# Two-layer trunk: gated short convolution, causal attention, two FFNs, final norm

A Trainium2 kernel in Tile, and a series of changes to it. Each change is traced through the code, then its result is given.

The kernel streams every weight unit of `PLAN` from `wall` into `raw` tiles with `Q` (unit 1 with `S`), and `split_next` turns each unit into a `hi` part on `S` (on `V` for the first two units) and a `lo` part on `V`. The tags `hi` and `lo` have `SPLITS = 6` slots each, so splitting unit u needs the slots of unit u - 6, which are free once the last matmul on that unit has been issued and done. The matmuls on `E` accumulate three products per weight block in PSUM banks of the tags `a` and `b`, four banks each. `InOrder` chains the instructions of each engine in code order, while Tile adds the data dependencies between engines. `slot` mixes splits with pending generator tasks, so `state["split"]` at each point of the code decides which slots a split waits for.

## The inputs

The reference program's inputs, by name, type and shape:

~~~text
x: float32 [1, 256, 1024]
mix_norm: float32 [2, 1024]
sc_w_in: float32 [1, 1024, 3072]
sc_w_conv: float32 [1, 3, 1024]
sc_w_out: float32 [1, 1024, 1024]
moba_w_qkv: float32 [1, 1024, 3072]
moba_w_o: float32 [1, 1024, 1024]
ffn_norm: float32 [2, 1024]
ffn_w_up: float32 [2, 1024, 5632]
ffn_w_conv: float32 [2, 3, 5632]
ffn_w_down: float32 [2, 2816, 1024]
final_norm: float32 [1024]
~~~

## The kernel

This version passes the check below.

~~~python
from contextlib import ExitStack
from functools import partial
import numpy as np
import concourse.bass as bass
import concourse.tile as tile
from concourse import mybir
from concourse._compat import with_exitstack
F32 = mybir.dt.float32
F32R = mybir.dt.float32r
AF = mybir.ActivationFunctionType
ALU = mybir.AluOpType
P = 128
D = 1024
T = 256
DFF = 2816
NH = 16
HD = 64
ND = D // P
NF = DFF // P
EPS = 1e-6
NEG = -1e30
U = 1024
LAG_MIX = 3
LAG_FFN = 4
NG = 4
GROUPS = 4
LOADS = 4
SPLITS = 6
NBIG = 14
NT = 10
LINE = 128
INPUTS_AT = {0: 0, "out": 0, 1: 0, "down0": 0, 2: 0, "o": 0, 3: 0, "down1": 0}
NPS = 7
def in_turn(w):
    return w.reshape(*w.shape[:-1], -1, 2).swapaxes(-1, -2).reshape(w.shape)
WARM = 7
FIRST = [(0, ((0, 0),)), (0, ((0, 1), (0, 2)))]
FIRST += [(k, tuple((j, i) for i in range(3))) for k, j in ((0, 1), (1, 0), (1, 1))]
FIRST += [(k, tuple((j, i) for j in range(2) for i in range(3))) for k in range(2, ND)]
def weight_plan():
    plan = [("first", n) for n in range(len(FIRST))]
    for j in range(ND):
        if j > 1:
            plan += [("in", 0, 1, j), ("in", 0, 2, j), ("in", 0, 0, j)]
        if j >= LAG_MIX:
            plan.append(("out", 0, j - LAG_MIX))
    plan += [("out", 0, j) for j in range(ND - LAG_MIX, ND)]
    for layer in range(2):
        if layer == 1:
            for g in range(GROUPS):
                plan += [(n, g, half) for n in "qk" for half in range(2)]
                if g in (0, GROUPS - 1):
                    plan += [("v", g // 2, c) for c in range(4)]
            plan += [("o", m) for m in range(ND)]
        for j in range(NF):
            plan += [("up", layer, 0, j), ("up", layer, 1, j)]
            if j >= LAG_FFN:
                plan.append(("down", layer, j - LAG_FFN))
        plan += [("down", layer, j) for j in range(NF - LAG_FFN, NF)]
    return plan
PLAN = weight_plan()
INDEX = {k: i for i, k in enumerate(PLAN)}
NU = len(PLAN)
def weights_at(u, part):
    n = PLAN[u]
    if n[0] == "v" or n[:2] == ("down", 1):
        return 64
    if n[0] == "up" and n[1] == 1 and n[3] > LAG_FFN:
        return 16 if part == "lo" else 48
    second = {"first": n[1] % 2, "in": n[2:3] == (2,), "out": True, "down": False, "up": n[2:3] == (1,)}
    return 16 if second.get(n[0], n[-1] % 2) else 48
WIDTH = [P * len(FIRST[k[1]][1]) if k[0] == "first" else U for k in PLAN]
CHUNKS = [[0, 1, 2, 3, 4], [5, 6], [7, 8], [9, 10]]
while CHUNKS[-1][-1] + 1 < NU:
    _s = CHUNKS[-1][-1] + 1
    CHUNKS.append(list(range(_s, min(_s + 2, NU))))
CHUNK_OF = {u: (c, sum(WIDTH[v] for v in us if v < u)) for c, us in enumerate(CHUNKS) for u in us}
CHUNK_WIDTH = [sum(WIDTH[u] for u in us) for us in CHUNKS]
CHUNK_START = [P * sum(CHUNK_WIDTH[:c]) for c in range(len(CHUNKS))]
class InOrder:
    def __init__(self, tc, engine):
        self.tc, self.engine, self.last = tc, engine, None
    def __getattr__(self, name):
        f = getattr(self.engine, name)
        def call(*args, **kw):
            r = f(*args, **kw)
            if self.last is not None:
                self.tc.add_manual_dep(
                    r.ins,
                    self.last.name,
                    mybir.DependencyInfo(
                        mybir.DependencyClass.NoSync, mybir.DependencyReason.DATA
                    ),
                    reason="issue order",
                )
            self.last = r.ins
            return r
        return call
@with_exitstack
def trunk(ctx: ExitStack, tc: tile.TileContext, x, wall, small, ropes, masks, final, out):
    nc = tc.nc
    V, S, G, E, Q = (
        InOrder(tc, e) for e in (nc.vector, nc.scalar, nc.gpsimd, nc.tensor, nc.sync)
    )
    cp = ctx.enter_context(tc.tile_pool(name="cp", bufs=1))
    wp = ctx.enter_context(tc.tile_pool(name="wp", bufs=LOADS))
    ap_ = ctx.enter_context(tc.tile_pool(name="act", bufs=2))
    pp = ctx.enter_context(tc.tile_pool(name="pp", bufs=4, space=bass.MemoryType.PSUM))
    head = cp.tile([P, NG * ND + 2 * T], F32, name="head")
    gn_c = head[:, : NG * ND]
    xt = [head[:, NG * ND :].rearrange("p (a t) -> p a t", a=2)]
    xt += [cp.tile([P, 2, T], F32, name=f"xt{i}") for i in range(1, 4)]
    sm = cp.tile([P, 3 * ND + 2 * 3 * 2 * NF], F32, name="sm")
    rope = cp.tile([P, 3, T], F32, name="rope")
    mk = cp.tile([P, P + T], F32, name="mk")
    ones = cp.tile([P, P], F32, name="ones")
    eps = cp.tile([P, 80], F32, name="eps")[:, 0:1]
    ones_r = cp.tile([P, P + 80], F32R, name="ones_r")[:, :P]
    def line(pool, w, off=0, dtype=F32, **kw):
        return pool.tile([P, -(-(off + w) // LINE) * LINE], dtype, **kw)[:, off : off + w]
    class Turned:
        def __init__(self, places):
            self.columns = places.rearrange("p a i -> p i a")
            self.places = places
    def by_place(v):
        return v.rearrange("p (i a) -> p a i", a=2)
    def turned(**kw):
        return Turned(ap_.tile([P, T], F32R, **kw).rearrange("p (a i) -> p a i", a=2))
    def gain(i, m):
        return gn_c[:, i * ND + m : i * ND + m + 1]
    def mix_tap(t, j):
        o = t * ND + j
        return sm[:, o : o + 1]
    def ffn_tap(layer, t, half, j):
        o = 3 * ND + ((layer * 3 + t) * 2 + half) * NF + j
        return sm[:, o : o + 1]
    state = {"dma": 0, "split": 0}
    raw, hi, lo = {}, {}, {}
    def load_chunk(queue=None):
        c = state["dma"]
        state["dma"] += 1
        w = CHUNK_WIDTH[c]
        raw[c] = wp.tile([P, w], F32, name=f"raw{c}", tag="raw", bufs=LOADS)
        if queue is None:
            load_part(Q, c, 0, w)
    def load_part(queue, c, a, b):
        s = CHUNK_START[c]
        src = wall[s : s + P * CHUNK_WIDTH[c]].rearrange("(p f) -> p f", p=P)
        queue.dma_start(raw[c][:, a:b], src[:, a:b])
    def load_unit(queue, u):
        c, o = CHUNK_OF[u]
        load_part(queue, c, o, o + WIDTH[u])
    def load_x(queue, *ks):
        o = NG * ND
        a, b = o + ks[0] * T if ks[0] else 0, o + (ks[-1] + 1) * T
        if ks[-1] < 2:
            dst = head[:, a:b]
        else:
            dst = xt[ks[0] // 2][:, ks[0] % 2 : ks[-1] % 2 + 1, :].rearrange("p a t -> p (a t)")
        queue.dma_start(dst, x[:, a:b])
    def split_next(later=False):
        u = state["split"]
        if u >= NU:
            return
        state["split"] += 1
        c, o = CHUNK_OF[u]
        while state["dma"] <= min(c + LOADS - 1, len(CHUNKS) - 1):
            load_chunk()
        w = WIDTH[u]
        src = raw[c][:, o : o + w]
        at = {n: weights_at(u, n) for n in ("hi", "lo")}
        hi[u], lo[u] = (
            line(wp, U + 127 - at[n], at[n], F32R, name=f"{n}{u}", tag=n, bufs=SPLITS)[:, :w]
            for n in ("hi", "lo")
        )
        if u < 2:
            V.tensor_copy(hi[u], src)
            V.tensor_sub(lo[u], src, hi[u].bitcast(F32))
            if u == 0:
                scaled(0, (0,), nm0)
            return
        S.activation(hi[u], src, AF.Copy)
        low = partial(V.tensor_sub, lo[u], src, hi[u].bitcast(F32))
        if later:
            return low
        low()
    def unit(key):
        u = INDEX[key]
        while state["split"] <= u:
            split_next()
        return hi[u], lo[u]
    tasks = []
    def spawn(*gens):
        tasks.extend(gens)
    def slot(splits=1, ahead=True):
        for _ in range(splits if ahead else 0):
            split_next()
        def place(g):
            return g.__name__ != "gathered", (g.__name__ == "rotate") == ahead
        for g in sorted(tasks, key=place):
            if next(g, StopIteration) is StopIteration:
                tasks.remove(g)
        for _ in range(0 if ahead else splits):
            split_next()
    def bank(name, tag="b"):
        return pp.tile([P, 2, T], F32, name=name, tag=tag, bufs=4)
    class Norm:
        def __init__(self):
            self.xh, self.xl, self.sq, self.total = [None] * ND, [None] * ND, [], None
            self.plain, self.both = [None] * ND, [None] * ND
    def xslice(m):
        return xt[m // 2][:, m % 2, :]
    def square(i, pair, nm):
        nm.sq.append(pair_tile(f"sq{i}_{pair}"))
        S.activation(nm.sq[-1], xt[pair], AF.Square)
    def sum_squares(i, nm, early=False):
        if early:
            a = nm.sq[0]
            for pair in range(1, 4):
                V.tensor_add(a, a, nm.sq[pair])
                yield
        else:
            a, b, c, d = nm.sq
            V.tensor_add(a, a, b)
            V.tensor_add(c, c, d)
            yield
            V.tensor_add(a, a, c)
        total = half_tile(f"total{i}")
        V.tensor_add(total, a[:, 0, :], a[:, 1, :])
        nm.total = [
            ap_.tile([P, T], F32R, name=f"total{c}{i}", tag=f"total{c}", bufs=1) for c in "hl"
        ]
        V.tensor_copy(nm.total[0], total)
        V.tensor_sub(nm.total[1], total, nm.total[0].bitcast(F32))
    def scaled(i, ms, nm):
        for m in ms:
            tile_ = ap_.tile([P, 2 * T], F32R, name=f"x{i}_{m}", tag=f"x{m}", bufs=1)
            if i == 2:
                x_ = xslice(m).rearrange("p (a i) -> p a i", a=2)
                parts = tile_.rearrange("p (c a i) -> p c a i", c=2, a=2)
                nm.plain[m] = tuple(tile_[:, c * T : (c + 1) * T] for c in range(2))
            else:
                x_ = by_place(xslice(m))
                parts = tile_.rearrange("p (a c i) -> p c a i", c=2, a=2)
                nm.both[m] = tile_.rearrange("p (a i) -> p i a", a=2)
            xh, xl = (Turned(parts[:, c]) for c in range(2))
            h, l = xh.places, xl.places
            S.activation(h, x_, AF.Copy, scale=gain(i, m))
            V.scalar_tensor_tensor(
                l, x_, gain(i, m), h.bitcast(F32), op0=ALU.mult, op1=ALU.subtract
            )
            nm.xh[m], nm.xl[m] = xh.columns, xl.columns
    def prep(i, pair, nm, splits=2):
        scaled(i, (2 * pair, 2 * pair + 1), nm)
        if pair:
            square(i, pair - 1, nm)
        if pair == 3:
            square(i, pair, nm)
            sums = sum_squares(i, nm)
            next(sums)
            for _ in range(splits):
                split_next()
            next(sums, None)
    def table(func):
        t = line(ap_, 1, name="table", tag="table", bufs=1)
        S.activation(t, ones[:, 0:1], func)
    def finish_norm(i, nm, squared=False, tag="b"):
        ps = bank(f"ss{i}", tag=tag)
        for part, total in enumerate(nm.total):
            E.matmul(
                ps[:, 0, :], ones_r, total, start=part == 0, stop=part == 1, skip_group_check=True
            )
        rms = line(ap_, T, name=f"rms{i}", tag="rms", bufs=1)
        S.activation(rms, ps[:, 0, :], AF.Sqrt, bias=eps, scale=1.0 / D)
        nm.r = line(ap_, T, name=f"rstd{i}", tag="rstd", bufs=2)
        V.reciprocal(nm.r, rms)
        if squared:
            nm.r2 = ap_.tile([P, T], F32, name=f"rstd2{i}", tag="rstd2", bufs=1)
            V.tensor_mul(nm.r2, nm.r, nm.r)
    def by_token(nm):
        nm.rc = line(ap_, 2, name="rc", tag="rc", bufs=1)
        diagonal = half_tile("diagonal")
        for t in range(2):
            V.tensor_tensor_reduce(
                diagonal[:, :P], nm.r[:, t * P : (t + 1) * P], ident,
                op0=ALU.mult, op1=ALU.add, scale=1.0, scalar=0.0, accum_out=nm.rc[:, t : t + 1],
            )
    def passes(dst, w, a, start, stop):
        wh, wl = w
        ah, al = a
        kw = {"skip_group_check": True}
        E.matmul(dst, wh, ah, start=start, stop=False, **kw)
        E.matmul(dst, wh, al, start=False, stop=False, **kw)
        E.matmul(dst, wl, ah, start=False, stop=stop, **kw)
    def project(dst, w, nm, ks=range(ND), start=True):
        wh, wl = w
        for k in ks:
            s = slice(k * P, (k + 1) * P)
            passes(
                dst, (wh[:, s], wl[:, s]), (nm.xh[k], nm.xl[k]), start=start and k == 0, stop=k == ND - 1
            )
    def project_both(dst, w, nm, ks=range(ND)):
        wh, wl = w
        kw = {"skip_group_check": True}
        for k in ks:
            s = slice(k * P, (k + 1) * P)
            E.matmul(
                dst.rearrange("p c t -> p (c t)"), wh[:, s], nm.both[k], start=k == 0, stop=False, **kw
            )
            E.matmul(dst[:, 0, :], wl[:, s], nm.xh[k], start=False, stop=k == ND - 1, **kw)
    class Accum:
        def __init__(self, name):
            self.b = [bank(f"{name}{i}", tag="a") for i in range(4)]
        def add(self, key, a, first, last, ms=range(ND)):
            wh, wl = unit(key)
            for m in ms:
                s = slice(m * P, (m + 1) * P)
                passes(
                    self.b[m // 2][:, m % 2, :],
                    (wh[:, s], wl[:, s]),
                    a,
                    start=first and m % 2 == 0,
                    stop=last,
                )
        def finish(self, keys, parts, then):
            for pair in range(4):
                for m in (2 * pair, 2 * pair + 1):
                    for n, (key, a) in enumerate(zip(keys, parts)):
                        self.add(key, a, False, n == len(keys) - 1, [m])
                V.tensor_add(xt[pair], xt[pair], self.b[pair])
                if pair:
                    then(pair - 1)
            then(3)
    class TokenAccum:
        def __init__(self, name):
            self.b = [
                [bank(f"{name}{t}{h}").rearrange("p a t -> p (a t)") for h in range(2)]
                for t in range(2)
            ]
        def seed(self, t, h, x):
            S.activation(self.b[t][h], x, AF.Copy)
        def add(self, key, a, first, last, ts=range(2), cols=((0, 512), (512, D))):
            wh, wl = (w.rearrange("p (h a i) -> p h i a", h=2, a=2) for w in unit(key))
            kw = {"skip_group_check": True}
            for t in ts:
                ah, al = (v[:, t * P : (t + 1) * P] for v in a)
                for c0, c1 in cols:
                    s = (slice(None), c0 // 512, slice(c0 % 512 // 2, (c0 % 512 + c1 - c0) // 2))
                    if c0 == self.CUT:
                        dst = self.end
                    else:
                        dst = self.b[t][c0 // 512][:, c0 % 512 : c0 % 512 + c1 - c0]
                    E.matmul(dst, ah, wh[s], start=False, stop=False, **kw)
                    E.matmul(dst, al, wh[s], start=False, stop=False, **kw)
                    E.matmul(dst, ah, wl[s], start=False, stop=last, **kw)
        CUT = 768
        def finish(self, keys, parts, then):
            self.end = bank("end", tag="a")[:, 0, :]
            S.activation(self.end, self.b[1][1][:, self.CUT - 512 :], AF.Copy)
            both, last = ((0, 512), (512, D)), len(keys) - 1
            norm = self.norm(0, self.b[0], (0, 512, D))
            for n, (key, a) in enumerate(zip(keys, parts)):
                for cols in both:
                    self.add(key, a, False, n == last, [0], [cols])
                    if n == last:
                        next(norm)
            cuts = (0, 512, self.CUT, D)
            b = (self.b[1][0], self.b[1][1][:, : self.CUT - 512], self.end)
            norm = self.norm(1, b, cuts)
            for cols in zip(cuts, cuts[1:]):
                for n, (key, a) in enumerate(zip(keys, parts)):
                    self.add(key, a, False, n == last, [1], [cols])
                next(norm)
        def norm(self, t, b, cuts):
            ss, rms, r = (
                ap_.tile([P, 4], F32, name=f"{n}4_{t}", tag=f"{n}4", bufs=2)
                for n in ("ss", "rms", "r")
            )
            of = [pair_tile(f"of{t}{h}").rearrange("p a t -> p (a t)") for h in range(2)]
            of = [of[c // 512][:, c % 512 : c % 512 + e - c] for c, e in zip(cuts, cuts[1:])]
            gains = [gain_row[:, c:e] for c, e in zip(cuts, cuts[1:])]
            sq = pair_tile(f"sq4_{t}").rearrange("p a t -> p (a t)")
            last = len(b) - 1
            for n, v in enumerate(b):
                square = sq[:, : cuts[n + 1] - cuts[n]]
                S.activation(square, v, AF.Square, scale=D**-0.5, accum_out=ss[:, n : n + 1])
                if n == last:
                    break
                V.tensor_mul(of[n], v, gains[n])
                so_far = ss[:, n : n + 1]
                V.tensor_scalar(
                    ss[:, 3:4], so_far, EPS if n == 0 else ss[:, 3:4], None, op0=ALU.add
                )
                yield
            S.activation(rms[:, 0:1], ss[:, last : last + 1], AF.Sqrt, bias=ss[:, 3:4])
            V.reciprocal(r[:, 0:1], rms[:, 0:1])
            rows = out[t * P : (t + 1) * P]
            S.activation(of[0], of[0], AF.Copy, scale=r[:, 0:1])
            V.scalar_tensor_tensor(
                of[last], b[last], r[:, 0:1], gains[last], op0=ALU.mult, op1=ALU.mult
            )
            (S if t else Q).dma_start(rows[:, 0:512], of[0])
            Q.dma_start(rows[:, cuts[last] : D], of[last])
            if last == 2:
                V.tensor_scalar(of[1], of[1], r[:, 0:1], None, op0=ALU.mult)
                Q.dma_start(rows[:, cuts[1] : cuts[2]], of[1])
            yield
    def split_act(h, l, v):
        S.activation(h, v, AF.Copy)
        V.tensor_sub(l, v, h.bitcast(F32))
    def half_tile(name):
        return ap_.tile([P, T], F32, name=name, tag="t", bufs=NT)
    def pair_tile(name):
        return ap_.tile([P, 2, T], F32, name=name, tag="big", bufs=NBIG)
    def split_turned(name, v):
        h, l = (turned(name=name + c, tag="ps" + c, bufs=NPS) for c in "hl")
        split_act(h.places, l.places, by_place(v))
        return h.columns, l.columns
    def split_tiles(name, kind):
        return tuple(
            line(ap_, T, INPUTS_AT[kind], F32R, name=name + c, tag="ps" + c, bufs=NPS) for c in "hl"
        )
    def taps(*parts):
        for y, src, w in parts:
            S.activation(y, src, AF.Copy, scale=w(2))
        for t in (1, 0):
            o = 2 - t
            for y, src, w in parts:
                V.scalar_tensor_tensor(
                    y[:, o:], src[:, : T - o], w(t), y[:, o:], op0=ALU.mult, op1=ALU.add
                )
    V.memset(ones, 1.0)
    V.memset(eps, EPS)
    V.tensor_copy(ones_r, ones)
    for _ in range(4):
        load_chunk("by unit")
    load_unit(Q, 0)
    load_x(S, 0)
    load_unit(S, 1)
    load_unit(Q, 2)
    load_x(Q, 1)
    load_unit(Q, 3)
    load_unit(Q, 4)
    load_x(Q, 2)
    load_unit(Q, 5)
    load_x(Q, 3)
    load_unit(Q, 6)
    load_x(Q, 4, 5)
    load_unit(Q, 7)
    load_unit(Q, 8)
    load_x(Q, 6, 7)
    load_unit(Q, 9)
    load_unit(Q, 10)
    Q.dma_start(sm, small)
    ident = mk[:, 0:P]
    causal1 = mk[:, P : P + T]
    causal0 = causal1[:, P:T]
    table(AF.Sqrt)
    nm0 = nm = Norm()
    busy = bank("busy", tag="a")
    for _ in range(WARM):
        E.matmul(busy[:, 0, :P], ones, ones, start=True, stop=True)
    ys = {}
    def mix_cv(j, cv_ps, out_y):
        cn, cv, y = (half_tile(f"{n}{j}") for n in ("cn", "cv", "y"))
        V.tensor_mul(cn, cv_ps[:, 0, :], nm0.r2)
        V.tensor_mul(cv, cv_ps[:, 1, :], cn)
        yield
        taps((y, cv, lambda t: mix_tap(t, j)))
        G.tensor_mul(y, y, nm0.r)
        out_y.append(y)
    def mix_b(j, b_ps, in_y, wait=1):
        for _ in range(wait):
            yield
        yb = half_tile(f"yb{j}")
        V.tensor_mul(yb, b_ps[:, 0, :], in_y[0])
        yield
        ys[j] = split_turned(f"ys{j}", yb)
    firsts = [(bank(f"cv{j}", tag="a"), bank(f"b{j}", tag="a")) for j in range(2)]
    sums = sum_squares(0, nm, True)
    for n, (k, cols) in enumerate(FIRST):
        if k and cols[0] == (0, 0):
            scaled(0, (k,), nm)
            unit(("first", n))
            if k % 2 == 0:
                square(0, k // 2 - 1, nm)
            if k in (5, 7):
                next(sums)
        wh, wl = unit(("first", n))
        three = [(wh, nm.xh[k]), (wh, nm.xl[k]), (wl, nm.xh[k])]
        for w, x_ in three if n else three[::2] + three[1:2]:
            for c, (j, i) in enumerate(cols):
                E.matmul(
                    firsts[j][i // 2][:, i % 2, :],
                    w[:, c * P : (c + 1) * P],
                    x_,
                    start=k == 0 and w is wh and x_ is nm.xh[k] and i != 1,
                    stop=k == 7 and w is wl,
                    skip_group_check=True,
                )
    square(0, 3, nm)
    for _ in sums:
        pass
    for _ in range(3):
        split_next()
    finish_norm(0, nm, squared=True)
    for j, (cv_ps, b_ps) in enumerate(firsts):
        box = []
        spawn(mix_cv(j, cv_ps, box), mix_b(j, b_ps, box, 2 + j))
    for j in range(2, ND):
        cv_ps, b_ps, box = bank(f"cv{j}"), bank(f"b{j}"), []
        project(cv_ps[:, 0, :], unit(("in", 0, 1, j)), nm)
        slot(1 + (j in (4, 7)))
        project(cv_ps[:, 1, :], unit(("in", 0, 2, j)), nm, start=False)
        spawn(mix_cv(j, cv_ps, box))
        slot()
        project(b_ps[:, 0, :], unit(("in", 0, 0, j)), nm)
        spawn(mix_b(j, b_ps, box))
        slot()
        if j >= LAG_MIX:
            if j == LAG_MIX:
                acc = Accum("mo")
            acc.add(("out", 0, j - LAG_MIX), ys[j - LAG_MIX], j == LAG_MIX, False)
            slot()
    for j in range(ND - LAG_MIX, ND - 2):
        acc.add(("out", 0, j), ys[j], False, False)
        slot()
    while tasks:
        slot(0)
    nm = Norm()
    acc.finish(
        [("out", 0, j) for j in (ND - 2, ND - 1)],
        [ys[j] for j in (ND - 2, ND - 1)],
        lambda pair: prep(1, pair, nm),
    )
    def ffn(layer, nm, i, then):
        acc, ps = (TokenAccum if then is None else Accum)(f"fo{layer}"), {}
        gus = {}
        tag = "ab"[then is not None]
        gns = {}
        def gathered(j, h):
            S.activation(gns[j][:, h, :], gus[j][h][:, 1, :], AF.Copy)
            V.tensor_add(gns[j][:, h, :], gus[j][h][:, 0, :], gns[j][:, h, :])
            yield
        def whole(j):
            gn, y = gns.pop(j), pair_tile(f"gy{layer}_{j}")
            s, p = half_tile(f"s{layer}_{j}"), half_tile(f"p{layer}_{j}")
            V.tensor_mul(gn, gn, nm.r[:, None, :].to_broadcast([P, 2, T]))
            yield
            taps(*((y[:, h, :], gn[:, h, :], partial(ffn_tap, layer, half=h, j=j)) for h in range(2)))
            yield
            S.activation(s, y[:, 0, :], AF.Silu)
            V.tensor_mul(p, s, y[:, 1, :])
            yield
            if layer == 0:
                ps[j] = split_turned(f"ps{layer}_{j}", p)
                return
            ps[j] = split_tiles(f"ps{layer}_{j}", f"down{layer}")
            split_act(*ps[j], p)
        for j in range(NF):
            if layer == 0 and j == 2:
                Q.dma_start(rope, ropes)
                Q.dma_start(mk, masks)
            gu = gus[j] = [bank(f"gu{layer}_{j}_{h}", tag=tag) for h in range(2)]
            gns[j] = pair_tile(f"gn{layer}_{j}")
            wg, wu = unit(("up", layer, 0, j)), unit(("up", layer, 1, j))
            if j == 0:
                for ks in ((0, 1), (2, 3), (4, 5), (6, 7)):
                    project_both(gu[0], wg, nm, ks)
                    project_both(gu[1], wu, nm, ks)
                spawn(gathered(0, 0), gathered(0, 1))
                if then is None:
                    spawn(turn(acc))
                slot()
                slot()
            else:
                project_both(gu[0], wg, nm)
                spawn(gathered(j, 0))
                slot()
                project_both(gu[1], wu, nm)
                spawn(gathered(j, 1))
                if j == 1:
                    finish_norm(i, nm, tag=tag)
                    table(AF.Silu)
                    spawn(whole(0))
                spawn(whole(j))
                slot()
            if j >= LAG_FFN:
                acc.add(("down", layer, j - LAG_FFN), ps[j - LAG_FFN], j == LAG_FFN, False)
                slot()
        last = range(NF - 2 - (then is None), NF)
        for j in range(NF - LAG_FFN, last[0]):
            acc.add(("down", layer, j), ps[j], False, False)
            slot()
        while tasks:
            slot(0)
        table(AF.Sqrt)
        acc.finish([("down", layer, j) for j in last], [ps[j] for j in last], then)
    nm2 = Norm()
    ffn(0, nm, 1, lambda pair: prep(2, pair, nm2))
    nm = nm2
    vts = cp.tile([P, 2, NH, HD], F32, name="vts")
    vt = [vts[:, t] for t in range(2)]
    ohl = line(ap_, 4 * ND * T // 2, INPUTS_AT["o"], F32R, name="ohl", tag="ohl", bufs=1)
    ohl = ohl.rearrange("p (c g a t) -> p c g a t", c=2, a=2, t=T)
    qkr, probs, pts, os_, held = {}, {}, {}, {}, []
    def rotate(n, g, i, ps):
        a, b = pair_tile(f"{n}a{g}"), pair_tile(f"{n}b{g}")
        def product(dst, half, turns):
            V.tensor_mul(
                dst.rearrange("p c (a i) -> p c a i", a=2),
                by_place(ps[half][:, i, :])[:, None].to_broadcast([P, 2, 2, T // 2]),
                turns.rearrange("p c (a i) -> p c a i", a=2),
            )
        product(a, 0, rope[:, 1:3, :])
        yield
        product(b, 1, rope[:, 0:2, :])
        V.tensor_add(a, a, b)
        qkr[n, g] = a
    def group(g):
        ps = [bank(f"qk{g}_0"), None]
        for i, n in enumerate("qk"):
            if g == 0 and i == 0:
                ps[1] = bank(f"qk{g}_1")
                units = [unit((n, g, half)) for half in range(2)]
                for ks in ((0, 1), (2, 3), (4, 5), (6, 7)):
                    for half in range(2):
                        project(ps[half][:, 0, :], units[half], nm, ks)
            for half in range(2):
                if ps[half] is None:
                    ps[half] = bank(f"qk{g}_{half}")
                if g or i:
                    project(ps[half][:, i, :], unit((n, g, half)), nm, start=i == 0)
                if half == 0:
                    (held.append if g == 0 else spawn)(rotate(n, g, i, ps))
                slot(ahead=g < 2)
                yield
    def v_stage(half):
        vps = [bank(f"v{half}_{t}").rearrange("p a t -> p (a t)") for t in range(2)]
        for c in range(4):
            wh, wl = (
                w.rearrange("p (k a i) -> p k i a", k=2, a=2) for w in unit(("v", half, c))
            )
            for k2 in range(2):
                k = 2 * c + k2
                s = (slice(None), k2)
                for t in range(2):
                    ts_ = slice(t * P, (t + 1) * P)
                    xh, xl = (x_[:, ts_] for x_ in nm.plain[k])
                    kw = {"skip_group_check": True}
                    E.matmul(vps[t], xh, wh[s], start=k == 0, stop=False, **kw)
                    E.matmul(vps[t], xl, wh[s], start=False, stop=False, **kw)
                    E.matmul(vps[t], xh, wl[s], start=False, stop=k == 7, **kw)
            if c == 3:
                spawn(evac_v(half, vps))
            slot(ahead=half == 0)
            yield
    def evac_v(half, vps):
        for t in range(2):
            S.activation(
                vt[t][:, half * 8 : half * 8 + 8, :],
                vps[t].rearrange("p (h d) -> p h d", d=HD),
                AF.Copy,
                scale=nm.rc[:, t : t + 1],
            )
        yield
    SPANS = ((0, T, 1), (T, T + P, 0))
    def scores(g):
        q, k = qkr.pop(("q", g)), qkr.pop(("k", g))
        ps = [bank(f"s{g}_{h}", tag="a").rearrange("p a t -> p (a t)") for h in range(4)]
        for half in range(2):
            for c0, c1, t in SPANS:
                for h in range(4):
                    rows = slice(32 * h, 32 * h + 32)
                    E.matmul(
                        ps[h][:, c0:c1],
                        q[rows, half, t * P : (t + 1) * P],
                        k[rows, half, : c1 - c0],
                        start=half == 0 and t == 1,
                        stop=half == 1,
                        skip_group_check=True,
                    )
        spawn(softmax(g, ps))
        if g:
            next(tasks[-1])
    def softmax(g, ps):
        sm = [pair_tile(f"sm{g}_{h}").rearrange("p a t -> p (a t)") for h in range(4)]
        mx, nmx, sums, inv = (
            line(ap_, 8, name=f"{n}{g}", tag=n) for n in ("mx", "nmx", "sums", "inv")
        )
        parts = [(2 * h + t, h, slice(c0, c1)) for h in range(4) for c0, c1, t in SPANS]
        for c, h, cols in parts:
            V.tensor_tensor_reduce(
                sm[h][:, cols], ps[h][:, cols], causal1 if c % 2 else causal0,
                op0=ALU.add, op1=ALU.max, scale=1.0, scalar=NEG, accum_out=mx[:, c : c + 1],
            )
            if c % 4 == 2:
                two = slice(2 * h - 2, 2 * h + 2)
                V.tensor_scalar(nmx[:, two], mx[:, two], -(HD**-0.5), None, op0=ALU.mult)
        if g == 0:
            yield
        for c, h, cols in parts:
            v = sm[h][:, cols]
            S.activation(
                v, v, AF.Exp, bias=nmx[:, c : c + 1], scale=HD**-0.5, accum_out=sums[:, c : c + 1]
            )
        yield
        V.reciprocal(inv, sums)
        for c, h, cols in parts:
            v = sm[h][:, cols]
            V.tensor_scalar(v, v, inv[:, c : c + 1], None, op0=ALU.mult)
        probs[g] = sm
    def transpose(g):
        sm = probs.pop(g)
        pts[g] = []
        for h in range(4):
            pt = bank(f"pt{g}_{h}", tag="a").rearrange("p a t -> p (a t)")
            E.transpose(pt[:, 0:P], sm[h][:, T : T + P], ident)
            E.transpose(pt[:, P:T], sm[h][:, 0:P], ident)
            E.transpose(pt[:, T : T + P], sm[h][:, P:T], ident)
            sb = pair_tile(f"ptsb{g}_{h}").rearrange("p a t -> p (a t)")[:, : T + P]
            S.activation(sb, pt[:, : T + P], AF.Copy)
            pts[g].append(sb)
    def values(g, now=False):
        pt = pts.pop(g)
        o = bank(f"o{g}")
        for e in range(2):
            for t in range(2):
                for h in (2 * e, 2 * e + 1):
                    E.matmul(
                        o[h % 2 * HD : (h % 2 + 1) * HD, e, t * P : T],
                        vt[t][:, 4 * g + h, :],
                        pt[h][:, T * t : T * t + (T if t == 0 else P)],
                        start=e == 0 and t == 0,
                        stop=t == 1,
                        skip_group_check=True,
                    )
        hl = [ohl[:, c, g].rearrange("p e (a i) -> p e a i", a=2) for c in range(2)]
        for e in range(2):
            os_[2 * g + e] = tuple(v[:, e].rearrange("p a i -> p i a") for v in hl)
        def split_values():
            split_act(*hl, o.rearrange("p e (i a) -> p e a i", a=2))
            yield
        spawn(split_values())
        if now:
            next(tasks[-1])
    def stage(*gens):
        for g in gens:
            yield from g
    steps = stage(group(0), v_stage(0))
    for n, _ in enumerate(steps):
        if n == 2:
            finish_norm(2, nm)
            V.tensor_mul(rope, rope, nm.r[:, None, :].to_broadcast([P, 3, T]))
            spawn(*held)
            table(AF.Exp)
        if n == 5:
            by_token(nm)
        if n == 7:
            scores(0)
    for g in range(1, GROUPS):
        last = g == GROUPS - 1
        steps = stage(group(g), *([v_stage(1)] if last else []))
        for n, _ in enumerate(steps):
            if n == 0 and g > 1:
                scores(g - 1)
                values(g - 2)
            if n == 3:
                transpose(g - 1)
            if n == 4:
                scores(g)
    transpose(GROUPS - 1)
    ao = [bank(f"ao{pair}") for pair in range(2)]
    def part(m, ks):
        ps = ao[m // 2]
        wh, wl = unit(("o", m))
        for k in ks:
            s = slice(k * P, (k + 1) * P)
            passes(
                ps[:, m % 2, :],
                (wh[:, s], wl[:, s]),
                os_[k],
                start=m % 2 == 0 and k == 0,
                stop=k == ND - 1,
            )
    early = range(ND // 2)
    part(0, early)
    part(1, early)
    split_next()
    values(GROUPS - 2, True)
    values(GROUPS - 1, True)
    table(AF.Sqrt)
    part(2, early)
    ao += [bank(f"ao{pair}", tag="a") for pair in range(2, 4)]
    blocks = vts.rearrange("p t n d -> p (t n d)").rearrange("p (j m a) -> p j m a", m=ND, a=32)
    rest = {}
    def turn_pair(pair):
        V.transpose(
            blocks[:, :, 2 * pair : 2 * pair + 2, :].rearrange("p j m a -> p m j a"),
            xt[pair].rearrange("p m (j a) -> p m j a", a=32),
        )
    def turn(acc):
        turn_pair(3)
        yield
        rows = blocks.rearrange("p (t q) m a -> p t q (m a)", t=2)
        moved = rest["moved"]
        for i in range(4):
            for q in range(4):
                Q.dma_start(
                    moved[32 * q : 32 * q + 32, :, i * T : (i + 1) * T], rows[32 * i : 32 * i + 32, :, q]
                )
            if i % 2:
                yield
        for _ in range(3):
            yield
        for t in range(2):
            for h in range(2):
                acc.seed(t, h, moved[:, t, h * 2 * T : (h + 1) * 2 * T])
            yield
    nm = Norm()
    for pair in range(4):
        for m in (2 * pair, 2 * pair + 1):
            part(m, range(ND // 2 if m < 3 else 0, ND))
            if m % 2 == 0:
                low = split_next(later=True)
        V.tensor_add(xt[pair], xt[pair], ao[pair])
        low()
        scaled(3, (2 * pair, 2 * pair + 1), nm)
        slot()
        if pair:
            square(3, pair - 1, nm)
            turn_pair(pair - 1)
    square(3, 3, nm)
    for _ in sum_squares(3, nm):
        pass
    late = line(ap_, 4 * ND * T // 2, 0, F32, name="late", tag="ohl", bufs=1)
    rest["moved"] = late[:, : 2 * D].rearrange("p (t c) -> p t c", t=2)
    gain_row = late[:, 2 * D : 3 * D]
    Q.dma_start(gain_row, final.to_broadcast([P, D]))
    ffn(1, nm, 3, None)
def shape_constants():
    half = HD // 2
    inv = np.float32(10000.0) ** (-np.arange(half, dtype=np.float32) / np.float32(half))
    ang = np.arange(T, dtype=np.float32)[:, None] * inv.astype(np.float32)[None, :]
    cos, sin = np.cos(ang).T, np.sin(ang).T
    c4, s4 = np.concatenate([cos] * 4, 0), np.concatenate([sin] * 4, 0)
    ropes = np.stack([-s4, c4, s4], 1).astype(np.float32)
    masks = np.zeros((P, P + T), np.float32)
    masks[:, :P] = np.eye(P)
    row, col = np.arange(P)[:, None], np.arange(P)[None, :]
    masks[:, 2 * P : 3 * P] = np.where(col <= row, 0.0, NEG)
    return ropes, masks
def kernel(**inputs):
    import concourse.bacc as bacc
    from concourse.bass_utils import run_bass_kernel_spmd
    a = {k: np.asarray(v) for k, v in inputs.items()}
    order = np.arange(D).reshape(4, ND, 32).transpose(1, 0, 2).reshape(-1)
    for k in ("x", "mix_norm", "ffn_norm", "sc_w_out", "moba_w_o"):
        a[k] = a[k][..., order]
    for k in ("sc_w_in", "ffn_w_up", "moba_w_qkv"):
        a[k] = a[k][:, order]
    a["ffn_w_down"] = [a["ffn_w_down"][0][:, order], a["ffn_w_down"][1]]
    def columns(w, c):
        return w[:, c].reshape(ND, P, len(c)).transpose(1, 0, 2)
    def head_columns(base, g, half):
        h = base + 4 * g * HD + np.arange(4 * HD).reshape(4, 2, HD // 2)
        return h[:, half].reshape(-1)
    def weight(key):
        kind = key[0]
        if kind == "first":
            k, cols = FIRST[key[1]]
            w = a["sc_w_in"][0].reshape(ND, P, 3, ND, P)[k][:, [1, 2, 0]]
            return np.stack([w[:, i, j] for j, i in cols], 1)
        if kind == "in":
            return columns(a["sc_w_in"][0], key[2] * D + key[3] * P + np.arange(P))
        if kind == "out":
            return a["sc_w_out"][0][key[2] * P : (key[2] + 1) * P]
        if kind == "up":
            return columns(a["ffn_w_up"][key[1]], key[2] * DFF + key[3] * P + np.arange(P))
        if kind == "down":
            w = a["ffn_w_down"][key[1]][key[2] * P : (key[2] + 1) * P]
            return in_turn(w.reshape(P, 2, 512)) if key[1] else w
        if kind == "v":
            w = a["moba_w_qkv"][0][:, 2 * D + key[1] * 512 : 2 * D + (key[1] + 1) * 512]
            return in_turn(w.reshape(ND, P, 512)[2 * key[2] : 2 * key[2] + 2].transpose(1, 0, 2))
        if kind in "qk":
            return columns(a["moba_w_qkv"][0], head_columns(D * "qk".index(kind), *key[1:]))
        return columns(a["moba_w_o"][0], key[1] * P + np.arange(P))
    units = [np.ascontiguousarray(weight(k)).reshape(P, -1) for k in PLAN]
    wall = np.concatenate(
        [np.concatenate([units[u] for u in us], 1).reshape(-1) for us in CHUNKS]
    )
    gains = np.stack([a["mix_norm"][0], a["ffn_norm"][0], a["mix_norm"][1], a["ffn_norm"][1]])
    small = np.concatenate(
        [a["sc_w_conv"][0].reshape(3 * ND, P), a["ffn_w_conv"].reshape(2 * 3 * 2 * NF, P)]
    ).T
    ropes, masks = shape_constants()
    x = a["x"][0].T.reshape(ND, P, T).transpose(1, 0, 2).reshape(P, ND * T)
    arrays = {
        "x": np.concatenate([gains.reshape(NG * ND, P).T, x], 1),
        "wall": wall,
        "small": small,
        "ropes": ropes,
        "masks": masks,
        "final": a["final_norm"].reshape(1, D),
    }
    arrays = {k: np.ascontiguousarray(v) for k, v in arrays.items()}
    nc = bacc.Bacc("TRN2", target_bir_lowering=False, num_devices=1)
    args = [
        nc.dram_tensor(n, v.shape, mybir.dt.from_np(v.dtype), kind="ExternalInput").ap()
        for n, v in arrays.items()
    ]
    args.append(nc.dram_tensor("out", (T, D), F32, kind="ExternalOutput").ap())
    with tile.TileContext(nc) as tc:
        trunk(tc, *args)
    r = run_bass_kernel_spmd(nc, [arrays], core_ids=[0])
    got = np.asarray(r.results[0]["out"])
    return np.ascontiguousarray(got.reshape(1, T, D))
~~~

## The check

Each version is built for the chip and then run in the instruction-level simulator with its race detector on. The run must end, and the outputs must be finite and agree with the reference within bounds. A version can fail by a data race (a PSUM bank conflict among them), a semaphore race, a deadlock, NaN or inf, wrong values, a read of memory that it has not written, or a refusal by the build. The simulator fills memory that was never written with NaN and refuses most reads of bytes that still belong to an earlier tile. Tile gives a tile its slot at its first write; tiles of one tag take their slots in the order in which the code first writes them, while other ready work may be reordered; a deadlock over slots is found when the kernel is built.

## Change 1, to the kernel above

~~~diff
--- before.py
+++ after.py
@@ -327,6 +327,8 @@
                 for m in (2 * pair, 2 * pair + 1):
                     for n, (key, a) in enumerate(zip(keys, parts)):
                         self.add(key, a, False, n == len(keys) - 1, [m])
+                if pair == 0 and keys[0][0] == "out":
+                    split_next()
                 V.tensor_add(xt[pair], xt[pair], self.b[pair])
                 if pair:
                     then(pair - 1)
@@ -576,7 +578,7 @@
             else:
                 project_both(gu[0], wg, nm)
                 spawn(gathered(j, 0))
-                slot()
+                slot(0 if layer == 0 and j == LAG_FFN + 2 else 1)
                 project_both(gu[1], wu, nm)
                 spawn(gathered(j, 1))
                 if j == 1:
~~~

The change adds one `split_next()` at pair 0 of the `out` projection's `Accum.finish`, and calls one layer 0 `slot` of `ffn`, at `j == LAG_FFN + 2`, with no split. Two things are to be checked: whether the `hi` and `lo` slots taken at pair 0 have no reader left in `finish`, and whether the `split_next()` before `values(GROUPS - 2, True)` takes slots needing nothing from `values`.

`weight_plan` puts `("out", 0, 5)` at index 34 and the two keys of this `finish` at 35 and 36. Before it, 11 first units, 3 plain splits, 25 in the `j` loop and 1 after `("out", 0, 5)` make `state["split"]` 40. The added call splits unit 40, which takes the slots of unit 34. The matmuls on 34 are issued by `acc.add` before `finish`, so the wait points only backwards.

One unit ahead, the `ffn` splits follow their readers closely: at `j == 4` units 51, 52 and 53 replace 45, 46 and 47, each just after the call that reads it. At `j == 6` `slot(0)` runs its tasks without a split, and the next split puts 57 on 51, so the lead is gone.

The count is then 41 + 2 in `prep` + 63 in `ffn` + 2 in `prep` + 24 in the attention slots = 132. The `split_next()` before `values(GROUPS - 2, True)` puts unit 132 on 126, `("v", 1, 3)`, last read in `v_stage(1)`. `S` waits there for nothing that `values` produces.

Verdict: it passes the check.

Result: the version passed the check.

## Change 2, to the kernel above

~~~diff
--- before.py
+++ after.py
@@ -327,6 +327,8 @@
                 for m in (2 * pair, 2 * pair + 1):
                     for n, (key, a) in enumerate(zip(keys, parts)):
                         self.add(key, a, False, n == len(keys) - 1, [m])
+                if pair == 0 and state["split"] < INDEX[keys[0]] + SPLITS - 1:
+                    split_next()
                 V.tensor_add(xt[pair], xt[pair], self.b[pair])
                 if pair:
                     then(pair - 1)
@@ -576,7 +578,7 @@
             else:
                 project_both(gu[0], wg, nm)
                 spawn(gathered(j, 0))
-                slot()
+                slot(layer == 1 or j < NF - 1)
                 project_both(gu[1], wu, nm)
                 spawn(gathered(j, 1))
                 if j == 1:
~~~

The change drops one split at the last layer 0 `j` of `ffn` and adds, at pair 0 of `Accum.finish`, a split conditional on `state["split"]`. Two things are to be checked: whether any unit split under that condition takes `hi` and `lo` slots with no reader left in `finish`, and whether the split count entering the attention layer keeps the `split_next()` before `values` off slots still to be read.

At the `out` call the count is 11 + 3 + 25 + 1 = 40, and `INDEX[keys[0]] + SPLITS - 1` is 35 + 5 = 40, so the test is false and no unit is split. `prep` adds 2. In layer 0, `slot(layer == 1 or j < NF - 1)` becomes `slot(False)` at `j == 21`, whose `range` is empty, so `ffn` makes 8 + 53 + 2 = 63 splits and its `finish` starts at 105.

There `keys[0]` has index 101 and the limit is 106, so unit 105 is split at pair 0. It takes the slots of unit 99, `("down", 0, 18)`, whose matmuls are issued by their own `acc.add` before `finish`. `finish` itself reads only 101 and 102.

`then(3)` splits 106 and 107 onto 100 and 101, after the last matmul of `finish`. Attention begins at 108 and its 24 slot splits give 132. The `split_next()` before `values` puts unit 132 on 126, `("v", 1, 3)`, whose last reader is in `v_stage(1)`. No `o` unit is displaced before `values` has written `os_`.

Verdict: it passes the check.

Result: the version passed the check.

## Change 3, on top of change 1

~~~diff
--- before.py
+++ after.py
@@ -327,8 +327,6 @@
                 for m in (2 * pair, 2 * pair + 1):
                     for n, (key, a) in enumerate(zip(keys, parts)):
                         self.add(key, a, False, n == len(keys) - 1, [m])
-                if pair == 0 and keys[0][0] == "out":
-                    split_next()
                 V.tensor_add(xt[pair], xt[pair], self.b[pair])
                 if pair:
                     then(pair - 1)
~~~

The change removes the `split_next()` at pair 0 of the `out` `Accum.finish` and keeps the layer 0 `slot` call that makes no split. Two things are to be checked: whether every unit is split, both `hi` and `lo`, before its matmuls with the count one lower, and whether the deferred `low()` calls in the `o` loop still write each `lo` before its first read.

`state["split"]` is 40 at the `out` `finish`, and `prep` makes it 42. `ffn` still makes 63 splits, so a step `j` of layer 0 after `j == 6` starts at 49 + 3(j - 4), while it reads at most unit 47 + 3(j - 4). Attention starts at 40 + 2 + 63 + 2 = 107. `group(0)` reads 103 to 106, and its four slots split 107 to 110 for `v_stage(0)`. Groups 1, 2 and 3 start at 115, 119 and 123 and read from 111, 115 and 119; the slots of group 3 split 123 to 126 before `v_stage(1)`. Every read unit is already split in both parts.

Before `values` the count is 131, and unit 131 takes the slots of 125, read in `v_stage(1)`. In the `o` loop, `low = split_next(later=True)` then handles units 132, 134, 136 and 138, one per pair.

`low()` runs in the same pair, after `V.tensor_add(xt[pair], xt[pair], ao[pair])`. Unit 132 is read at `m` = 5 in pair 2, unit 134 at `m` = 7 in pair 3, and 136 and 138 only in `ffn`. Each `lo` is written before its first read.

Verdict: it passes the check.

Result: the version passed the check.

## Change 4, on top of change 2

~~~diff
--- before.py
+++ after.py
@@ -578,7 +578,7 @@
             else:
                 project_both(gu[0], wg, nm)
                 spawn(gathered(j, 0))
-                slot(layer == 1 or j < NF - 1)
+                slot()
                 project_both(gu[1], wu, nm)
                 spawn(gathered(j, 1))
                 if j == 1:
~~~

The change restores the plain `slot()` after the first projection of every `ffn` step from `j == 1` on and keeps the conditional split at pair 0 of `Accum.finish`. Two things are to be checked: whether the condition on `state["split"]` admits in either `finish` only a split whose slots have no reader left there, and whether the `split_next()` before `values(GROUPS - 2, True)` takes slots whose readers are already issued.

The count at the `out` `finish` is 11 + 3 + 25 + 1 = 40. Its `keys[0]` has index 35, so the test is 40 < 40 and fails. `prep` adds 2. With the plain `slot()`, layer 0 of `ffn` makes 2 splits in each of 4 steps, 3 in each of 18, and 2 in the tail, 64 in all, so its `finish` begins at 106. There `keys[0]` has index 101 and the test is 106 < 106, which also fails. The condition admits no split in either call.

The restored split at `j == 21` is unit 101, which takes the slots of 95, `("down", 0, 16)`, read at `j == 20`. The tail puts 104 on 98 and 105 on 99, both already read by `acc.add`.

`prep` puts 106 and 107 on 100 and 101 after the matmuls of `finish`, which leaves 108. Attention makes 24 slot splits, giving 132. The `split_next()` before `values(GROUPS - 2, True)` then puts unit 132 on 126, `("v", 1, 3)`, and all matmuls on 126 are issued in `v_stage(1)`.

Verdict: it passes the check.

Result: the version passed the check.

## Change 5, on top of change 2

~~~diff
--- before.py
+++ after.py
@@ -327,7 +327,7 @@
                 for m in (2 * pair, 2 * pair + 1):
                     for n, (key, a) in enumerate(zip(keys, parts)):
                         self.add(key, a, False, n == len(keys) - 1, [m])
-                if pair == 0 and state["split"] < INDEX[keys[0]] + SPLITS - 1:
+                if pair == 0 and keys[0][0] == "out":
                     split_next()
                 V.tensor_add(xt[pair], xt[pair], self.b[pair])
                 if pair:
~~~

The change makes the pair 0 split of `Accum.finish` depend on the `out` key instead of `state["split"]`, leaving the split dropped at layer 0's last `j`. Two things are to be checked: whether each split between the two places takes `hi` and `lo` slots whose readers are already issued, and whether the count is back to one that keeps the `split_next()` before `values` free of a cycle.

At the `out` `finish` the count is 40, so the split at pair 0 is unit 40 on the slots of 34, `("out", 0, 5)`, whose matmuls stand before `finish`. `prep` puts 41 and 42 on 35 and 36 once all matmuls of `finish` are issued. From there layer 0 runs one unit ahead of its former count. Steps `j` 0 to 3 put 43 to 50 on 37 to 44, each after its reader. At `j == 4` units 51, 52 and 53 take the slots of 45, 46 and 47, each directly after `project_both(gu[0], wg, nm)`, `project_both(gu[1], wu, nm)` or `acc.add`. All six numbers grow by 3 per step, so each later split also follows its reader.

At `j == 21` the count is 41 + 2 + 8 + 51 = 102. The first `slot` makes no split, and the next two put 102 on 96 and 103 on 97, both read in this step.

The tail brings 106. The second `finish` has a `down` key and splits nothing at pair 0, `prep` brings 108, and attention's 24 slots bring 132. The `split_next()` before `values` puts 132 on 126, read in `v_stage(1)`, so no cycle forms there.

Verdict: it passes the check.

Result: the version passed the check.

## Change 6, to the kernel above

~~~diff
--- before.py
+++ after.py
@@ -327,6 +327,8 @@
                 for m in (2 * pair, 2 * pair + 1):
                     for n, (key, a) in enumerate(zip(keys, parts)):
                         self.add(key, a, False, n == len(keys) - 1, [m])
+                if pair == 0 and keys[0][0] == "out":
+                    split_next()
                 V.tensor_add(xt[pair], xt[pair], self.b[pair])
                 if pair:
                     then(pair - 1)
~~~

The change adds one `split_next()` at pair 0 of the `out` projection's `Accum.finish` and alters no other split. Two things are to be checked: whether the unit split there takes `hi` and `lo` slots with no reader left in `finish`, and whether the `split_next()` before `values(GROUPS - 2, True)` takes slots whose last readers do not wait for the `os_` that `values` produces.

`state["split"]` is 40 when the `out` `finish` begins, so the added call splits unit 40 onto the slots of unit 34, `("out", 0, 5)`. Its matmuls are issued by `acc.add` before `finish`, and this place holds.

No other split is altered, so the count stays one higher: 41 + 2 in `prep` + 64 in layer 0 of `ffn` + 2 in `prep` + 24 in the attention slots = 133. The `split_next()` before `values(GROUPS - 2, True)` is therefore unit 133, and it needs the slots of unit 127, `("o", 0)`. All six `hi` slots belong to units 127 to 132, which are all `o` units.

Unit 127 has been read by `part(0, early)` only. Its other matmuls, for `ks` 4 to 7 in the `pair` loop, read `os_[4]` to `os_[7]`. Those are written by `split_values` of groups 2 and 3, through an `S.activation` in `split_act` that stands behind the `hi` write of unit 133 in `S` order. That write waits for the matmuls, the matmuls wait for `os_`, and `os_` waits behind that write: the circle is closed.

Verdict: it deadlocks.

Result: the version deadlocked.

~~~text
DeadlockException: Deadlock detected!
Tile hi133_4493 (needed by I-4495, InstActivation from kernel.py::86) is waiting for a slot of tag 'hi' of pool 'wp' (bufs=6); all of that tag's slots are held by hi127_4256, hi128_4286, hi129_4330, hi130_4401, hi131_4419, hi132_4437.
Tile raw69_4570 (needed by I-4571, InstDMACopy from kernel.py::86) is waiting for a slot of tag 'raw' of pool 'wp' (bufs=4); all of that tag's slots are held by raw65_4254, raw66_4328, raw67_4417, raw68_4491.
If the tiles on a line above must be live at the same time, raise bufs= for their tag or give some of them another tag.
  line 916, in kernel: with tile.TileContext(nc) as tc:
~~~

## Change 7, on top of change 2

~~~diff
--- before.py
+++ after.py
@@ -327,7 +327,7 @@
                 for m in (2 * pair, 2 * pair + 1):
                     for n, (key, a) in enumerate(zip(keys, parts)):
                         self.add(key, a, False, n == len(keys) - 1, [m])
-                if pair == 0 and state["split"] < INDEX[keys[0]] + SPLITS - 1:
+                if pair < 2:
                     split_next()
                 V.tensor_add(xt[pair], xt[pair], self.b[pair])
                 if pair:
~~~

The change replaces the condition on `state["split"]` in `Accum.finish` with `pair < 2`, so both calls of `finish` split a unit at pairs 0 and 1. Two things are to be checked: whether the slots taken at pair 1 can be released by matmuls that wait for nothing behind the split, and whether later splits, up to those before `values`, take slots whose readers need no later `S` or `V` work.

In the `out` `finish` pairs 0 and 1 split units 40 and 41 onto 34 and 35. Unit 35 is read up to pair 3, but those matmuls need only finished `ys` and weights. With 2 splits in `prep` and 63 in `ffn`, the second `finish` puts 107 and 108 on 101 and 102. `while tasks:` has already emitted `ps[20]` and `ps[21]`, so `E` runs on and both pairs hold.

`prep` then splits 109 and 110, and the first three slots of `group(0)` split 111, 112 and 113. Unit 113 needs the slots of 107, `("v", 0, 0)`, and this split stands before `finish_norm(2, nm)`, which follows at `n == 2`.

The matmuls on 107 write both `vps` banks. Tag `b` has four slots, filled by two `qk0` banks, `ss2` and the first `vps` bank, so the second must wait. `ss2` is freed by the Sqrt in `finish_norm`, behind the `hi` write of 113 on `S`. The `qk0` banks are freed by `rotate`, whose `rope` needs `nm.r`, computed from that Sqrt. The write of 113 waits for itself.

Verdict: it deadlocks.

Result: the version deadlocked.

~~~text
DeadlockException: Deadlock detected!
Tile v0_1_3602 (needed by I-3606, InstMatmult from kernel.py::86) is waiting for a slot of tag 'b' of pool 'pp' (bufs=4); all of that tag's slots are held by qk0_0_3467, qk0_1_3468, ss2_3557, v0_0_3601.
Tile hi113_3553 (needed by I-3555, InstActivation from kernel.py::86) is waiting for a slot of tag 'hi' of pool 'wp' (bufs=6); all of that tag's slots are held by hi107_3366, hi108_3383, hi109_3450, hi110_3454, hi111_3519, hi112_3523.
Tile raw59_3615 (needed by I-3616, InstDMACopy from kernel.py::86) is waiting for a slot of tag 'raw' of pool 'wp' (bufs=4); all of that tag's slots are held by raw55_3364, raw56_3448, raw57_3517, raw58_3551.
If the tiles on a line above must be live at the same time, raise bufs= for their tag or give some of them another tag.
[cut]
~~~

## Change 8, on top of change 1

~~~diff
--- before.py
+++ after.py
@@ -327,7 +327,7 @@
                 for m in (2 * pair, 2 * pair + 1):
                     for n, (key, a) in enumerate(zip(keys, parts)):
                         self.add(key, a, False, n == len(keys) - 1, [m])
-                if pair == 0 and keys[0][0] == "out":
+                if pair == 0 and state["split"] < INDEX[keys[0]] + SPLITS - 1:
                     split_next()
                 V.tensor_add(xt[pair], xt[pair], self.b[pair])
                 if pair:
~~~

The change makes the added split at pair 0 of `Accum.finish` depend on `state["split"]` instead of the `out` key, keeping the layer 0 `slot` without a split. Two things are to be checked: whether the condition admits in each `finish` only a split whose `hi` and `lo` slots have no reader left there, and whether the resulting count keeps the `split_next()` before `values` off slots still to be read.

At the `out` `finish` the count is 40 and the limit is 35 + 6 - 1 = 40, so the test fails and nothing is split there; `prep` brings 42. Layer 0 reaches `j == 6` at 42 + 8 + 6 = 56, where `slot(0)` makes no split. The next two slots put 56 on 50, `("down", 0, 1)`, read at `j == 5`, and 57 on 51, read by `project_both(gu[0], wg, nm)`. With 63 splits in `ffn`, the second `finish` starts at 105.

Its `keys[0]` has index 101, so the limit is 106 and the test holds. Unit 105 takes the slots of 99, `("down", 0, 18)`, whose matmuls are issued by `acc.add` before `finish`; the call itself reads 101 and 102 only.

`then(3)` puts 106 and 107 on 100 and 101, after all matmuls of `finish`. Attention starts at 108 and makes 24 slot splits, so the `split_next()` before `values` is unit 132. It takes the slots of 126, `("v", 1, 3)`, whose matmuls end in `v_stage(1)`. Every `o` unit keeps its slots until `os_` is written.

Verdict: it passes the check.

Result: the version passed the check.
